# A change to a kernel

A Trainium2 kernel in raw Bass. Each change is traced through the code before it is run; then its result is given, and at the end why.

## The inputs

From the reference program:

~~~python
D_MODEL = 1024
BATCH = 1
SEQ = 512
DEPTH = 1
DEC_BATCH = 8
DEC_SEQ = 8
PAST_LEN = 4096
PAGE_SIZE = 128
POOL_WIDTH = D_MODEL // 2
POOL_WINDOWS = (2, 4, 8, 16)
N_POOL_GROUPS = len(POOL_WINDOWS)
POOL_GROUP = POOL_WIDTH // N_POOL_GROUPS
POOL_HIST = max(POOL_WINDOWS) - 1
N_HEADS = 8
HEAD_DIM = 64
ATTN_WIDTH = N_HEADS * HEAD_DIM
MOBA_BLOCK = 256
MOBA_TOPK = 3
Q_BLOCK = 128
ATTN_SCALE = HEAD_DIM ** -0.5
MIX_IN = POOL_WIDTH + 3 * ATTN_WIDTH
MIX_WIDTH = POOL_WIDTH + ATTN_WIDTH
N_GROUPS = 4
EXPERTS_PER_GROUP = 8
N_EXPERTS = N_GROUPS * EXPERTS_PER_GROUP
EXPERT_TOPK = 2
D_FF_EXPERT = D_MODEL // 2
ROW_BLOCK = 128
EPS = 1e-6
kernel_name = 'hymba_pool_moba_hmoe_step'
_drawn_inputs = setup_inputs
def setup_inputs(seed: int = 0) -> dict:
    key = jax.random.key(seed)
    ks = jax.random.split(key, 32)
    f32 = jnp.float32
    D = D_MODEL
    n_pages = PAST_LEN // PAGE_SIZE
    n_used = DEC_BATCH * n_pages
    n_phys = n_used + max(1, n_used // 4)
    def nrm(k, shape, scale):
        return jax.random.normal(k, shape, f32) * scale
    return {
        'x_prompt': nrm(ks[0], (BATCH, SEQ, D), 1.0),
        'x_sample': nrm(ks[1], (DEC_BATCH, DEC_SEQ, D), 1.0),
        'cache_k': nrm(ks[2], (DEPTH, n_phys, PAGE_SIZE, N_HEADS, HEAD_DIM), 1.0),
        'cache_v': nrm(ks[3], (DEPTH, n_phys, PAGE_SIZE, N_HEADS, HEAD_DIM), 1.0),
        'state_pool': nrm(ks[4], (DEPTH, DEC_BATCH, POOL_HIST, POOL_WIDTH), 1.0),
        'page_table': jax.random.permutation(ks[5], n_phys)[:n_used].reshape(DEC_BATCH, n_pages).astype(jnp.int32),
        'c_prompt': nrm(ks[6], (BATCH, D), 1.0),
        'c_sample': nrm(ks[7], (DEC_BATCH, D), 1.0),
        'w_ada': nrm(ks[8], (DEPTH, D, 6 * D), 0.5 * D ** -0.5),
        'b_ada': nrm(ks[9], (DEPTH, 6 * D), 0.01),
        'g_attn_norm': 1.0 + nrm(ks[10], (DEPTH, D), 0.02),
        'w_in': nrm(ks[11], (DEPTH, D, MIX_IN), D ** -0.5),
        'g_q': 1.0 + nrm(ks[12], (DEPTH, HEAD_DIM), 0.02),
        'g_k': 1.0 + nrm(ks[13], (DEPTH, HEAD_DIM), 0.02),
        'w_pool': nrm(ks[14], (DEPTH, N_POOL_GROUPS, POOL_GROUP, POOL_GROUP), POOL_GROUP ** -0.5),
        'pool_scale': 1.0 + nrm(ks[15], (DEPTH, POOL_WIDTH), 0.02),
        'w_out': nrm(ks[16], (DEPTH, MIX_WIDTH, D), MIX_WIDTH ** -0.5),
        'g_ffn_norm': 1.0 + nrm(ks[17], (DEPTH, D), 0.02),
        'w_group': nrm(ks[18], (DEPTH, D, N_GROUPS), D ** -0.5),
        'b_group': nrm(ks[19], (DEPTH, N_GROUPS), 0.01),
        'w_expert': nrm(ks[20], (DEPTH, D, N_EXPERTS), D ** -0.5),
        'b_expert': nrm(ks[21], (DEPTH, N_EXPERTS), 0.01),
        'w_gate': nrm(ks[22], (DEPTH, N_EXPERTS, D, D_FF_EXPERT), D ** -0.5),
        'w_up': nrm(ks[23], (DEPTH, N_EXPERTS, D, D_FF_EXPERT), D ** -0.5),
        'w_down': nrm(ks[24], (DEPTH, N_EXPERTS, D_FF_EXPERT, D), D_FF_EXPERT ** -0.5),
    }
def setup_inputs(seed=0):
    import zlib
    import numpy as np
    out = dict(_drawn_inputs(seed))
    spreads = {}
    factors = {'cache_v': 3.164,
     'b_ada': 3.716,
     'g_attn_norm': 2.992,
     'g_q': 8.0,
     'g_k': 2.809,
     'pool_scale': 8.0,
     'g_ffn_norm': 5.665,
     'b_group': 8.0,
     'b_expert': 31.433}
    for name, (base, spread) in spreads.items():
        noise = np.random.default_rng([zlib.crc32(name.encode()), seed]).standard_normal(out[name].shape)
        drawn = base * np.exp(spread * noise) if base else spread * noise
        out[name] = jnp.asarray(drawn.astype(out[name].dtype))
    for name, factor in factors.items():
        out[name] = (out[name] * factor).astype(out[name].dtype)
    return out
~~~

## The kernel

This version passes the check below. Parts that the changes do not touch are left out, as marked.

~~~python
import concourse.bass as bass
from concourse import mybir
from contextlib import ExitStack
import numpy as np
D = 1024
NP, NB, NQ = 512, 8, 8
NS = NB * NQ
NT = NP + NS
KT = D // 128
NSEQ = 1 + NB
PW, AW, HD, NH = 512, 512, 64, 8
HIST = 15
PAST, PAGE, BLK, TOPK = 4096, 128, 256, 3
NBLK = PAST // BLK
CH = 512
NCH = PAST // CH
PPC = CH // PAGE
NE, FF = 32, 512
RB = 64
MAXBLK = NE + 2 * NT // RB
NOV = MAXBLK - NE
TT = (NT + 127) // 128
EPS = 1e-6
OFF = -1e30
FLOOR = -3e38
U = 4096
US = HIST + NQ
KVS = 6
UW = HIST + NP + NB * US
def const_layout():
    at, out = 0, {}
    for name, width in (("ident", 128), ("sel", NSEQ), ("heads", 128), ("before", 128), ("causal", NP),
                        ("jbias", BLK), ("blockoff", NBLK), ("newbias", NB // 2 * NS), ("iota", 64),
                        ("share", 4 * 16), ("valid", TT), ("payload", TT * 2), ("thr", 9),
                        ("slopes", NH), ("eps", 1), ("two", NOV // 2), ("ovid", NOV), ("half", 1), ("dump", 1)):
        out[name] = (at, width)
        at += width
    return out, at
def build_kernel(nc, d, o):
    f32, i32, u32 = mybir.dt.float32, mybir.dt.int32, mybir.dt.uint32
    ALU, ACT, AX = mybir.AluOpType, mybir.ActivationFunctionType, mybir.AxisListType
    ds = bass.ds
    ctx = ExitStack()
    with ctx:
        def sb(name, shape, dt=f32):
            return ctx.enter_context(nc.sbuf_tensor(name, shape, dt))
        def sem(name):
            return ctx.enter_context(nc.semaphore(name))
        ring = sb("ring", [128, 6 * U])
        wbuf = sb("wbuf", [128, U])
        xP = wbuf[:, :].rearrange("p (k t) -> p k t", k=KT)
        uxr = sb("uxr", [128, 4 * UW])
# ... lines 53 to 55 left out
        hP, hS = sb("hP", [128, KT, NP]), sb("hS", [128, KT, NS])
# ... lines 57 to 63 left out
        L = big[:, 0:PAST + 128]
        PT = [big[:, PAST + 128 + 512 * i:PAST + 128 + 512 * (i + 1)] for i in range(3)]
# ... lines 66 to 69 left out
        CL, CW = const_layout()
        cst = sb("cst", [128, CW])
        C = {n: cst[:, a:a + w] for n, (a, w) in CL.items()}
# ... lines 73 to 77 left out
        coef = part[:, 256:256 + KT * NSEQ].rearrange("p (k s) -> p k s", s=NSEQ)
# ... lines 79 to 109 left out
        B = [ctx.enter_context(nc.psum_tensor(f"bank{i}", [128, 512], f32)) for i in range(8)]
        h2d = nc.dram_tensor("h2d", (2 * NT, 512), f32, kind="Internal").ap()
        y2 = nc.dram_tensor("y2", (4 * NT, 512), f32, kind="Internal").ap()
# ... lines 113 to 134 left out
        def kv_region(x):
            r_ = x % KVS
            if r_ < 4 or x >= 4 * NCH * 2:
                return ring[:, r_ * 2048:(r_ + 1) * 2048]
            return wbuf[:, (r_ - 4) * 2048:(r_ - 3) * 2048]
        def k_at(x):
            return kv_region(x).rearrange("p (g j s) -> p g j s", g=PPC, j=4)
        def v_at(x):
            return kv_region(x).rearrange("p (g n) -> p g n", g=PPC)
        wo = [ring[:, i * U:(i + 1) * U].rearrange("p (k n) -> p k n", k=4) for i in (4, 3)]
        eslot = [[ring[:, i * U:(i + 1) * U] for i in three] for three in ((1, 2, 0), (5, 3, 4))]
        def chain(eng, sm, start=0):
            n = [0]
            def then(ins):
                n[0] += 1
                ins.then_inc(sm, 1)
                eng.wait_ge(sm, start + n[0])
            return then, n
# ... lines 153 to 161 left out
        def cut(n):
            a = at[0]
            at[0] += n
            assert at[0] <= 2048
            return rs[:, a:a + n]
# ... lines 167 to 201 left out
        def mo(n):
            a = o_[0]
            o_[0] += n
            assert o_[0] <= PAST + 128 + 33 * 64
            return big[:, a:a + n]
        Xg = [mo(512) for _ in range(2)]
        XT = [mo(512) for _ in range(2)]
# ... lines 209 to 217 left out
        NJ = 10
# ... lines 219 to 223 left out
        def sp_pages(ap):
            return nc.values_load_multi_w_load_instructions(
                ap, engines=(mybir.EngineType.SP,), min_val=0, max_val=d["v"].shape[0] - 1,
                skip_runtime_bounds_check_because="a page table names pages of the pool")[1]
# ... lines 228 to 236 left out
        def _(sp):
# ... lines 238 to 241 left out
            sp.dma_start(cst[:, :], d["consts"]).then_inc(s["small"], 16)
            sp.dma_start(wbuf[:, :], d["xP"]).then_inc(s["x_in"], 16)
            sp.dma_start(uxr[:, NT:NT + KT * NS], d["xS"]).then_inc(s["x_in"], 16)
            w_ada, w_in = d["w_ada"], d["w_in"]
# ... lines 246 to 254 left out
            def late_ada(x):
                if x not in late_load:
                    return
                j = late_load.index(x)
                if j in (0, 2):
                    sp.wait_ge(s["zP"], 4 if j == 0 else 8)
                else:
                    sp.wait_ge(s["ada_part"], 4 + late_before[j])
                i = late_slot[j]
                sp.dma_start(ring[:, i * U:(i + 1) * U], w_ada[4 + j]).then_inc(slot_full[i], 16)
            def pair_loads(pr):
                for y in range(4 * NCH):
# ... lines 267 to 271 left out
                    if x == 4:
                        sp.wait_ge(s["h_scaled"], 1 + KT)
                    if x == 64:
                        sp.wait_ge(s["zP"], 12)
# ... lines 276 to 289 left out
                    if x == 68:
                        sp.dma_start(wbuf[:, :], d["xP"]).then_inc(s["xP_back"], 16)
                    if x == 74:
                        sp.wait_ge(s["ypool_out"], 4)
# ... lines 294 to 306 left out
            def load_expert(e, p, blk=None):
                for i, w in enumerate((wg, wu, wd)):
                    if blk is not None:
                        sp.wait_ge(s[("gate_done", "gate_up", "down")[i]], blk + 1)
                    sp.dma_start(eslot[p][i], w[ds(e, 1), :, :].rearrange("a q n -> (a q) n")).then_inc(e_full[p][i], 16)
# ... lines 312 to 346 left out
            for t in range(TT - 1):
                sp.wait_ge(s["final"], NJ + KT * (t + 1))
                sp.dma_start(yT[:, :, 128 * t:128 * t + 128], xP[:, :, 128 * t:128 * t + 128]).then_inc(s["stored"], 16)
            sp.wait_ge(s["final"], NJ + KT * (TT - 1) + 2)
            sp.dma_start(yT[:, :, NP:NT], xS[:, :, :]).then_inc(s["stored"], 16)
# ... lines 352 to 357 left out
        def _(pool):
# ... lines 359 to 363 left out
            pool.wait_ge(s["zeroed"], 3)
            pool.wait_ge(s["h_scaled"], 1 + KT)
            pool.memset(uX[:, :, 0:HIST], 0.0).then_inc(s["zeroed"], 1)
            pool.wait_ge(s["zeroed"], 4)
# ... lines 368 to 393 left out
            for k in range(KT):
                pool.wait_ge(s["h_scaled2"], k + 1)
                pool.tensor_scalar(hP[:, k, :], hP[:, k, :], modT[:, 3 * KT + k, 0:1], None, ALU.add).then_inc(s["h2_ready"], 1)
            pool.wait_ge(s["mixS"], 1)
            pool.tensor_scalar(spread_last[:, 0:64], C["iota"], 2.0, C["half"], ALU.mult, ALU.add).then_inc(s["placed"], 1)
# ... lines 399 to 405 left out
            def gather(p):
                pool.indirect_dma_start(Xg[p], None, h2d, bass.IndirectOffsetOnAxis(gix[p][:, :], 0),
                                        bounds_check=2 * NT - 1, oob_is_err=False).then_inc(gathered[p], 16)
            def stage(dst, column, at):
                pool.sem_inc(s["settle"], 1)
                pool.tensor_copy(dst, column).then_inc(s["list_staged"], 1)
                pool.wait_ge(s["list_staged"], at)
# ... lines 413 to 427 left out
                pool.wait_ge(s["x_turned"], 2 * i + p + 2)
                pool.sem_inc(s["settle"], 1)
                gather(q)
                if last:
                    return
                pool.wait_ge(y_scat[p], 16 * i + 16)
                stage(six[p][:, :], tblS[:, 1, ds(2 * i + p, 1)], 4 * i + (2 * p + 5))
                pool.wait_ge(s["y_out"], 2 * i + p + 3)
                pool.wait_ge(y_scat[1 - p], 16 * i + 16 * (p + 1))
                pool.sem_inc(s["settle"], 1)
                pool.indirect_dma_start(y2, bass.IndirectOffsetOnAxis(six[p][:, :], 0), Yo[p], None,
                                        bounds_check=4 * NT - 1, oob_is_err=False)\
                    .then_inc(y_scat[p], 16)
            pool.wait_ge(s["filled"], 32)
            with pool.Fori(0, n_last) as i:
                for p in range(2):
                    pool_expert(i, p, False)
            pool.tensor_copy(last_two[:, 0:1], tblS[:, 0, ds(2 * n_last + 1, 1)]).then_inc(s["last_spread"], 1)
            pool.tensor_copy(last_two[:, 1:2], wtab[:, ds(2 * n_last + 1, 1)]).then_inc(s["last_spread"], 1)
            pool_expert(n_last, 0, False)
            pool_expert(n_last, 1, True)
        def norm_roots(act, sq_s, sum_s, root_s):
            for k in range(KT):
                act.activation(sq[:, k, 0:NP], xP[:, k, :], ACT.Square)
                act.activation(sq[:, k, NP:NT], xS[:, k, :], ACT.Square).then_inc(sq_s, 1)
            act.wait_ge(sum_s, 2)
            act.activation(rstd[:, 0:NP], B[4][:, :], ACT.Sqrt, scale=1.0 / D, bias=C["eps"])
            act.activation(rstd[:, NP:NT], B[5][:, 0:NS], ACT.Sqrt, scale=1.0 / D, bias=C["eps"]).then_inc(root_s, 1)
        def norm_shift(act, scaled_s, ready_s, shift):
            for k in range(KT):
                act.wait_ge(scaled_s, k + 2)
                act.activation(hP[:, k, :], hP[:, k, :], ACT.Identity, bias=modT[:, shift * KT + k, 0:1])\
                    .then_inc(ready_s, 1)
        def norm_pe(pe, sq_s, sum_s):
            for k in range(KT):
                pe.wait_ge(sq_s, k + 1)
                p_ = pe.matmul(B[4][:, :], ones[:, :], sq[:, k, 0:NP], start=k == 0, stop=k == KT - 1)
                s_ = pe.matmul(B[5][:, 0:NS], ones[:, :], sq[:, k, NP:NT], start=k == 0, stop=k == KT - 1)
            p_.then_inc(sum_s, 1)
            s_.then_inc(sum_s, 1)
        def norm_coef(dve, then, g, scale):
            then(dve.scalar_tensor_tensor(coef, modT[:, scale * KT:(scale + 1) * KT, :], 1.0,
                                          g.unsqueeze(2).to_broadcast([128, KT, NSEQ]), ALU.add, ALU.mult))
        def norm_scale(dve, then, scaled_s, rP, rS, shift):
            h4_ = hS[:, :, :].rearrange("p k (b q) -> p k b q", b=NB)
            then(dve.tensor_tensor(h4_, xS.rearrange("p k (b q) -> p k b q", b=NB),
                                   coef[:, :, 1:NSEQ].unsqueeze(3).to_broadcast([128, KT, NB, NQ]), ALU.mult))
            then(dve.tensor_tensor(hS[:, :, :], hS[:, :, :], rS.unsqueeze(1).to_broadcast([128, KT, NS]), ALU.mult))
            dve.tensor_tensor(h4_, h4_, modT[:, shift * KT:(shift + 1) * KT, 1:NSEQ].unsqueeze(3)
                              .to_broadcast([128, KT, NB, NQ]), ALU.add).then_inc(scaled_s, 1)
            for k in range(KT):
                dve.scalar_tensor_tensor(hP[:, k, :], xP[:, k, :], coef[:, k, 0:1], rP,
                                         ALU.mult, ALU.mult).then_inc(scaled_s, 1)
        pieces = [(qS[:, :, :].rearrange("p j t -> p (j t)"), 0), (kS[:, :, :].rearrange("p j t -> p (j t)"), 1)]
        pieces += [(qP[:, m, :], 0) for m in range(4)] + [(kP[:, m, :], 1) for m in range(4)]
        hsq = [vP[:, 0, 0:256], vP[:, 1, 0:256]] + [vP[:, m, :] for m in range(4)]
        hsq += [ring[:, 4 * U + 512 * m:4 * U + 512 * (m + 1)] for m in range(4)]
        hrt = [vP[:, 2, 0:256], vP[:, 3, 0:256]] + hsq[2:]
        square_at = {28: (2, 3), 32: (4, 5), 46: (6, 7), 48: (8, 9)}
        sum_at = {30: (2, 3), 34: (4, 5), 50: (6, 7), 52: (8, 9)}
        root_at = {31: (2, 3), 35: (4, 5), 51: (6, 7), 53: (8, 9)}
        norm_at = {38: 2, 39: 3, 40: 4, 41: 5, 55: 6, 56: 7, 57: 8, 58: 9}
        hbank = [B[3], B[2], B[5], B[3], B[7], B[3], B[5], B[7], B[5], B[3]]
        pool_at = {16: 0, 18: 1, 20: 2, 24: 3}
        pairs = [(j, i) for j in range(4) for i in range(4)]
        zbank = [B[6], B[5], B[6], B[5]]
        z_at = {1: (0, 2), 3: (0, 3), 6: (1, 0), 11: (1, 1), 15: (1, 2), 17: (1, 3), 26: (2, 0), 35: (2, 1),
                37: (2, 2), 39: (2, 3), 47: (3, 0), 55: (3, 1), 58: (3, 2), 59: (3, 3)}
        ypool_at = {63: 0, 64: 1, 65: 2, 66: 3}
        step_at = {g: x for x, g in enumerate((68, 69, 70, 71, 72, 73, 74, 75, 76, 77, 78, 80, 81, 82, 83, 84, 86, 87, 88, 89, 90,
                                               91, 92, 93, 95, 96, 97, 99, 100, 101, 102, 103, 104, 105, 106))}
        lower_at = {73: (0,), 75: (1,), 77: (2,), 79: (3, 4), 96: (5,), 99: (6,), 103: (7,)}
        mix_at = {107: (0,), 109: (1,), 110: (2,), 111: (3, 4), 113: (5,), 116: (6,), 119: (7,)}
        square2_at = {108: 0, 110: 1, 111: 2, 112: 3, 113: 4, 114: 5, 117: 6, 120: 7}
        sum2_at = {110: 0, 112: 1, 113: 2, 114: 3, 115: 4, 116: 5, 118: 6, 120: 7}
        def scored_by(g):
            return 2 * sum(1 for h, x in step_at.items() if h <= g and x % 2 == 0 and x < 32)
        def valued_by(g):
            return sum(1 for h, x in step_at.items() if h <= g and x % 2 == 0 and x >= 4)
        def lowered_by(g):
            return sum(len(ms) for h, ms in lower_at.items() if h <= g)
        def head_sums_by(g):
            return 2 + 2 * sum(1 for h in sum_at if h <= g)
        @block.scalar
        def _(act):
            act.wait_ge(s["small"], 64)
            act.wait_ge(s["zeroed"], 3)
            act.activation(scT[:, 0:KT * NSEQ], cT, ACT.Silu).then_inc(s["silu"], 1)
            act.wait_ge(s["x_in"], 32)
            norm_roots(act, s["squared"], s["sums"], s["rooted"])
            for u in range(4):
                act.wait_ge(s["ada_part"], u + 1)
                act.activation((part[:, :], part2)[u % 2], B[u % 2][:, :], ACT.Copy).then_inc(s["ada_copied"], 1)
            norm_shift(act, s["h_scaled"], s["h_ready"], 0)
            act.wait_ge(s["zP"], 1)
            act.activation(uX[:, 0, HIST:HIST + NP], B[7][:, :], ACT.Copy).then_inc(s["zP_out"], 1)
            def head_square(i):
                x = pieces[i][0]
                act.activation(hsq[i][:, 0:x.shape[1]], x, ACT.Square).then_inc(s["hsq"], 1)
            def head_root(i):
                w = pieces[i][0].shape[1]
                act.wait_ge(s["hsum"], i + 1)
                act.activation(hrt[i][:, 0:w], hbank[i][:, 0:w], ACT.Sqrt, scale=1.0 / HD, bias=C["eps"])\
                    .then_inc(s["hroot"], 1)
            act.wait_ge(s["zS_out"], 1)
            head_square(0)
            head_root(0)
            act.wait_ge(s["zS_out"], 4)
            head_square(1)
            act.wait_ge(s["placed"], 4)
            act.wait_ge(s["zP"], 2)
            act.activation(uX[:, 1, HIST:HIST + NP], B[4][:, :], ACT.Copy).then_inc(s["zP_out"], 1)
            def act_pair(pr, point):
                act.wait_ge(s["o_sum"], pr + 1)
                for c in range(NCH):
                    point(32 * pr + 2 * c)
                    act.wait_ge(s["s_out"], NCH * pr + c + 3)
                    if c >= 4:
                        act.wait_ge(s["g_summed"], NCH * pr + c - 1)
                    for n in range(2):
                        ins = act.activation(unused[2 * (c % 4) + n], B[c % 2][:, BLK * n:BLK * (n + 1)], ACT.Copy,
                                             accum_out=gsum[:, 2 * c + n:2 * c + n + 1])
                    ins.then_inc(s["g_summed"], 1)
                    point(32 * pr + 2 * c + 1)
                act.wait_ge(s["exp_bias"], pr + 1)
                def turned_out(g):
                    act.wait_ge(s["turned"], 8 * pr + g + 2)
                    if g >= 3:
                        act.wait_ge(s["kv_used"], KVS + 32 * pr + 16 + 2 * (g - 3) + 2)
                    act.activation(PT[g % 3], B[g % 2][:, :], ACT.Copy).then_inc(s["turned_out"], 1)
                    if g:
                        for n in range(2):
                            point(32 * pr + 16 + 2 * (g - 1) + n)
# ... lines 561 to 622 left out
            def turned_out_p(f):
                e, h = divmod(f, 2)
                i = pairs[e][1]
                act.wait_ge(s["p_turned"], f + 1)
                if e >= 2:
                    act.wait_ge(s["p_valued"], e - 1)
                act.activation(pPT[e % 2][h][:, 0:i + 1, :], B[7][:, 0:128 * (i + 1)].rearrange("p (t q) -> p t q", q=128),
                               ACT.Copy).then_inc(s["p_turned_out"], 1)
            def prompt_out(g):
# ... lines 632 to 650 left out
                if g in square2_at:
                    m = square2_at[g]
                    act.wait_ge(s["res1"], KT + m + 1)
                    if m >= 2:
                        act.wait_ge(s["sq_summed"], m - 1)
                    act.activation(sqt[m % 2], xP[:, m, :], ACT.Square).then_inc(s["squared2"], 1)
                if g == 122:
                    act.wait_ge(s["sums2"], 1)
                    act.activation(rms2[:, :], B[2][:, 0:4], ACT.Sqrt, scale=1.0 / D, bias=C["eps"]).then_inc(s["rooted2"], 1)
            def beside(g):
                projected_out(g)
                prompt_out(g)
# ... lines 663 to 676 left out
            def tok_out(t):
                r = min(128, NT - 128 * (t // 2))
                act.wait_ge(s["h2_turn"], t + 1)
                act.activation(h2tok[0:r, t // 2, 512 * (t % 2):512 * (t % 2) + 512], B[t % 2][0:r, :], ACT.Copy)\
                    .then_inc(s["h2_out"], 1)
            def tok_store(t):
                r = min(128, NT - 128 * t)
                act.wait_ge(s["h2_out"], 2 * t + 2)
                act.dma_start(h2d[256 * t:256 * t + 2 * r, :].rearrange("(p h) n -> p (h n)", h=2),
                              h2tok[0:r, t, :]).then_inc(s["h2_stored"], 16)
# ... lines 687 to 718 left out
        def _(dve):
# ... lines 720 to 723 left out
            def ada_add(u, bank):
                dve.wait_ge(s["ada_cols"], u + 1)
                dve.tensor_tensor(modT[:, 4 * u:4 * u + 4, :], bank[:, 0:4 * NSEQ].rearrange("p (c s) -> p c s", s=NSEQ),
                                  bcol[:, 4 * u:4 * u + 4].unsqueeze(2).to_broadcast([128, 4, NSEQ]), ALU.add)\
                    .then_inc(s["ada_done"], 1)
# ... lines 729 to 731 left out
            norm_coef(dve, then, g1, 1)
            norm_scale(dve, then, s["h_scaled"], rstd[:, 0:NP], rstd[:, NP:NT], 0)
            dve.wait_ge(s["h_scaled"], 1 + KT)
            then(dve.tensor_scalar(gq, gq, HD ** -0.5, None, ALU.mult))
            then(dve.memset(qst, 0.0))
            then(dve.memset(L[:, PAST:PAST + 128], 0.0))
            def z_copied(n_):
                dve.wait_ge(s["zS"], n_ + 1)
                dve.tensor_copy(zst[n_], B[5 + n_][:, :]).then_inc(s["zS_copied"], 1)
            def z_turned(n_):
                dve.wait_ge(s["zS_turned"], n_ + 1)
                return B[n_][:, :].rearrange("p (c h t) -> p c h t", c=4, h=2)
# ... lines 744 to 747 left out
            def head_norm(i):
                x, which = pieces[i]
                r = hrt[i][:, 0:x.shape[1]]
                dve.wait_ge(s["hroot"], i + 1)
                then(dve.reciprocal(r, r))
                dve.scalar_tensor_tensor(x, x, (gq, gk)[which], r, ALU.mult, ALU.mult).then_inc(s["normed"], 1)
# ... lines 754 to 756 left out
            PER = 10
# ... lines 758 to 767 left out
                def new_keys():
                    dve.wait_ge(s["new_scored"], pr + 1)
                    dve.wait_ge(s["newT"], pr + 1)
                    dve.tensor_tensor_reduce(L[:, PAST:PAST + NS], B[3][:, 0:NS], nb[:, ds(pr, 1), :].rearrange("p a t -> p (a t)"),
                                             1.0, FLOOR, ALU.add, ALU.max, nmax).then_inc(s["new_out"], 1)
# ... lines 773 to 833 left out
            def beside(x):
                if x in cols_at:
                    ada_add(4 + cols_at[x], B[7])
                if x in pool_at:
                    pooling(pool_at[x])
                if x in norm_at:
                    head_norm(norm_at[x])
            def prompt_softmax(g):
                if step_at.get(g, 32) < 32:
# ... lines 843 to 848 left out
                    for h in range(2):
                        lgt, z = plog[e % 2][h][:, 0:w], 6 * (e % 2) + h
                        if x % 2 == 0:
# ... lines 852 to 854 left out
                            dve.scalar_tensor_tensor(lgt, C["causal"][:, NP - w:NP], C["slopes"][:, 2 * j + h:2 * j + h + 1],
                                                     B[5 + h][:, 0:w], ALU.mult, ALU.add).then_inc(s["p_logits"], 1)
                            dve.wait_ge(s["p_logits"], 2 * e + h + 1)
                            dve.tensor_reduce(pst[:, z:z + 1], lgt, AX.X, ALU.max, negate=True).then_inc(s["p_neg"], 1)
                        else:
                            dve.wait_ge(s["p_exp"], 2 * e + h + 1)
# ... lines 861 to 886 left out
                if g == 122:
                    dve.wait_ge(s["rooted2"], 1)
                    then(dve.reciprocal(rms2[:, :], rms2[:, :]))
                    dve.tensor_tensor(spread.rearrange("p (t n) -> p t n", t=4), C["ident"].unsqueeze(1).to_broadcast([128, 4, 128]),
                                      rms2[:, :].unsqueeze(2).to_broadcast([128, 4, 128]), ALU.mult).then_inc(s["rms_spread"], 1)
                if g in (124, 125):
# ... lines 893 to 895 left out
                    for k in range(4 * (g - 124), 4 * (g - 123)):
                        dve.scalar_tensor_tensor(hP[:, k, :], xP[:, k, :], coef[:, k, 0:1], B[5][:, :],
                                                 ALU.mult, ALU.mult).then_inc(s["h_scaled2"], 1)
            def both(g):
                beside(g)
                prompt_softmax(g)
            for pr in range(4):
                dve_pair(pr, both)
            then(dve.tensor_tensor(halves, C["ident"][:, 0:36], C["ident"][:, 64:100], ALU.add))
            dve.wait_ge(s["mixS_turned"], 1)
            zt = B[3][:, :].rearrange("p (c h b q) -> p c h b q", c=4, h=2, b=NB)
# ... lines 907 to 914 left out
            then(dve.tensor_tensor(h4_, xS.rearrange("p k (b q) -> p k b q", b=NB),
                                   coef[:, :, 1:NSEQ].unsqueeze(3).to_broadcast([128, KT, NB, NQ]), ALU.mult))
            dve.wait_ge(s["sqS_done"], 1)
            dve.tensor_reduce(sumS, sqS.rearrange("p k t -> p t k"), AX.X, ALU.add).then_inc(s["sumS_ready"], 1)
# ... lines 919 to 970 left out
            NTH = 9
# ... lines 972 to 1015 left out
            named = B[5][:, 0:MAXBLK]
            free, scat, back = (hP[:, 2, MAXBLK * i:MAXBLK * (i + 1)] for i in range(3))
            dve.tensor_scalar(back, named, 2.0 * NT + 1, -2.0 * NT, ALU.is_gt, ALU.mult)
            then(dve.tensor_scalar(free, named, 1.0, C["dump"], ALU.is_lt, ALU.mult))
# ... lines 1020 to 1038 left out
            def dve_expert(i, p):
                dve.wait_ge(s["silu_ready"], 2 * i + p + 1)
                dve.tensor_tensor(aa[p], gs[p], B[2][:, 0:256], ALU.mult).then_inc(s["act_ready"], 1)
                dve.wait_ge(s["down"], 2 * i + p + 1)
                dve.wait_ge(y_scat[p], 16 * i + 16)
                dve.tensor_copy(Yo[p], B[4 + p][:, :]).then_inc(s["y_out"], 1)
# ... lines 1045 to 1053 left out
            def combine(t):
                r = min(128, NT - 128 * t)
                dve.wait_ge(y_back[t], 32)
                dve.wait_ge(s["weighted"], t + 1)
                dve.scalar_tensor_tensor(yc[t % 2][0:r, :], yb[t][1][0:r, :], wts[0:r, 1, t:t + 1], yc[t % 2][0:r, :],
                                         ALU.mult, ALU.add).then_inc(s["combined"], 1)
            def join_sample(f, bank, need):
                add = part[:, 0:4 * NS].rearrange("p (k b q) -> p k b q", k=4, b=NB)
                if need is not None:
                    dve.wait_ge(s["final"], need)
                then(dve.tensor_tensor(
                    add, bank.rearrange("p k (b q) -> p k b q", b=NB),
                    modT[:, 5 * KT + 4 * f:5 * KT + 4 * f + 4, 1:NSEQ].unsqueeze(3).to_broadcast([128, 4, NB, NQ]), ALU.mult))
                dve.tensor_tensor(xS[:, 4 * f:4 * f + 4, :], xS[:, 4 * f:4 * f + 4, :],
                                  part[:, 0:4 * NS].rearrange("p (k t) -> p k t", k=4), ALU.add).then_inc(s["final"], 1)
            dve.wait_ge(s["ada_done"], 14)
            for c in range(4):
                for h in range(2):
                    k = 4 * h + c
                    dve.wait_ge(s["c_turned"], 2 * c + h + 1)
                    dve.scalar_tensor_tensor(xP[:, k, :], join_bank[c][h][:, :], modT[:, 5 * KT + k, 0:1], xP[:, k, :],
                                             ALU.mult, ALU.add).then_inc(s["final"], 1)
            for f in range(2):
# ... lines 1077 to 1080 left out
            for t in range(TT):
                if t < TT - 1:
                    combine(t + 1)
                for f in range(2):
                    dve.wait_ge(s["c_turned"], NJ + 2 * t + f + 1)
                    bank = B[2 * (t % 2) + f]
                    if t < TT - 1:
                        for k in range(4 * f, 4 * f + 4):
                            x = xP[:, k, 128 * t:128 * t + 128]
                            dve.scalar_tensor_tensor(x, bank[:, (k % 4) * 128:(k % 4) * 128 + 128], modT[:, 5 * KT + k, 0:1], x,
                                                     ALU.mult, ALU.add).then_inc(s["final"], 1)
# ... lines 1092 to 1095 left out
        def _(pe):
# ... lines 1097 to 1099 left out
            pe.sem_inc(s["turned"], 1)
            pe.sem_inc(s["turned_out"], 1)
            pe.sem_inc(s["newT"], 1)
            pe.sem_inc(s["o_sum"], 1)
            pe.sem_inc(s["o_scaled"], 1)
            pe.sem_inc(s["oT_out"], 1)
            pe.sem_inc(s["y_out"], 2)
            pe.wait_ge(s["zeroed"], 3)
            pe.wait_ge(s["silu"], 1)
            norm_pe(pe, s["squared"], s["sums"])
            def ada_part(bank, w):
                for k in range(KT):
                    j = k % 4
                    last = pe.matmul(bank[32 * j:32 * j + 32, :], scT[:, NSEQ * k:NSEQ * k + 32], w[:, k, :], start=k < 4, stop=k >= 4)
                last.then_inc(s["ada_part"], 1)
            def columns(u):
                pe.wait_ge(s["ada_copied"], u + 1)
                pe.wait_ge(s["ada_done"], u + 1)
                for c in range(4):
                    last = pe.matmul(B[2 + u % 2][:, NSEQ * c:NSEQ * (c + 1)], (part[:, :], part2)[u % 2][:, 128 * c:128 * c + 128],
                                     C["sel"], start=True, stop=True)
                last.then_inc(s["ada_cols"], 1)
            for u in range(4):
                pe.wait_ge(slot_full[u], 16)
                ada_part(B[u % 2], slot[u])
                if u:
                    columns(u - 1)
            columns(3)
            def pool_tile(m, bank, k):
                return pe.matmul(bank[:, :], slot[4][:, k, 128 * m:128 * m + 128], hP[:, k, :], start=k == 0, stop=k == KT - 1)
            pe.wait_ge(s["h_scaled"], 1)
            pe.wait_ge(slot_full[4], 16)
            for k in range(KT):
                pe.wait_ge(s["h_ready"], k + 1)
                last = pool_tile(0, B[7], k)
            last.then_inc(s["zP"], 1)
            def sample_z(n, ks):
                for k in ks:
                    for h, i in enumerate(((0, 1), (3, 2))[n]):
                        last = pe.matmul(B[5 + n][64 * h:64 * h + 64, :], hS[:, k, :], slot[win_slot[i]][:, k, :],
                                         start=k == 0, stop=k == KT - 1)
                return last
            def turn_z(n):
                pe.wait_ge(s["zS_copied"], n + 1)
                for c in range(4):
                    last = pe.transpose(B[n][:, 128 * c:128 * c + 128], zst[n][:, 128 * c:128 * c + 128], C["ident"])
                last.then_inc(s["zS_turned"], 1)
            pe.wait_ge(slot_full[5], 16)
            sample_z(0, range(KT)).then_inc(s["zS"], 1)
            pe.wait_ge(slot_full[2], 32)
            pe.wait_ge(slot_full[3], 32)
            sample_z(1, range(3))
            turn_z(0)
            sample_z(1, range(3, 7))
            def head_sum(i):
                w = pieces[i][0].shape[1]
                pe.wait_ge(s["hsq"], i + 1)
                if i in (5, 8, 9):
                    pe.wait_ge(s["hroot"], 8 if i > 5 else 4)
                if i in (4, 7):
                    pe.wait_ge(s["ada_done"], 2 + 4 + (4 if i == 4 else 6))
                pe.matmul(hbank[i][:, 0:w], C["heads"], hsq[i][:, 0:w], start=True, stop=True).then_inc(s["hsum"], 1)
            head_sum(0)
            sample_z(1, (7,)).then_inc(s["zS"], 1)
            for k in range(4):
                pool_tile(1, B[4], k)
            turn_z(1)
            for k in range(4, KT):
                last = pool_tile(1, B[4], k)
            last.then_inc(s["zP"], 1)
            def pe_pair(pr, point):
                pe.wait_ge(s["q_staged"], pr + 1)
                if pr:
                    pe.wait_ge(s["hroot"], head_sums_by(32 * pr - 1))
                if valued_by(32 * pr - 1):
                    pe.wait_ge(s["p_stored"], valued_by(32 * pr - 1))
                def new_scores():
                    for j in range(4):
                        for i in range(2):
                            last = pe.matmul(B[3][32 * j:32 * j + 32, 0:NS], qst[:, i, j, :], kS[:, j, :], start=i == 0, stop=i == 1)
                    last.then_inc(s["new_scored"], 1)
# ... lines 1181 to 1198 left out
                def values(p, i, rhs, first, final):
                    for j in range(4):
                        last = pe.matmul(B[4][32 * j:32 * j + 32, 128 * i:128 * i + 128], p[:, 32 * j:32 * j + 32],
                                         rhs[:, 128 * j:128 * j + 128], start=first, stop=final)
                    return last
                def chunk_values(g):
                    if g == 0:
                        pe.wait_ge(s["o_scaled"], pr + 1)
                        pe.matmul(B[4][:, 0:256], C["ident"], L[:, PAST + 64:PAST + 128].unsqueeze(1).to_broadcast([128, 4, 64]),
                                  start=True, stop=False)
                    pe.wait_ge(s["turned_out"], 8 * pr + g + 2)
                    for i in range(2):
# ... lines 1211 to 1216 left out
                for g in range(8):
# ... lines 1218 to 1220 left out
                    for t in range(4):
                        a = (4 * g + t) * 128
                        last = pe.transpose(B[g % 2][:, 128 * t:128 * t + 128], L[:, a:a + 128], C["ident"])
                    last.then_inc(s["turned"], 1)
                    if g:
# ... lines 1226 to 1228 left out
                if pr == 3:
                    pe.wait_ge(s["rooted2"], 1)
                pe.transpose(B[2][:, 128:256], L[:, PAST:PAST + 128], C["ident"]).then_inc(s["newT"], 1)
                chunk_values(7)
                pe.wait_ge(s["newT_out"], pr + 1)
# ... lines 1234 to 1236 left out
                pe.wait_ge(s["o_scaled"], pr + 2)
                pe.transpose(B[2][:, 256:384], On[:, 0:128], C["ident"])
                pe.transpose(B[2][:, 368:496], On[:, 128:256], C["ident"]).then_inc(s["oT"], 1)
            pe.wait_ge(s["h_ready"], KT)
            def project(x):
                if x == 0:
                    head_sum(1)
                if x in cols_at:
                    j = cols_at[x]
                    pe.wait_ge(s["ada_copied"], 4 + 2 * j + 2)
                    for i in range(4):
                        last = pe.matmul(B[7][:, NSEQ * i:NSEQ * (i + 1)], late_parts[i // 2][:, 128 * (i % 2):128 * (i % 2) + 128],
                                         C["sel"], start=True, stop=True)
                    last.then_inc(s["ada_cols"], 1)
                if x in late_at:
# ... lines 1252 to 1266 left out
                if x in ypool_at:
# ... lines 1268 to 1276 left out
                    if g % 2:
                        pe.wait_ge(s["new_out"], x // 32 + 1)
                    pe.matmul(B[5 + g % 2][:, :], wpool[:, g, :], uX[:, g, HIST:HIST + NP], start=True, stop=True)
                    pe.matmul(B[7 - 4 * (g % 2)][:, 0:NS], wpool[:, g, :], uxs[:, g, :, HIST:US], start=True, stop=True)\
                        .then_inc(s["ypool"], 1)
                if x in z_at:
# ... lines 1283 to 1290 left out
                    for k in range(KT):
                        if i < 3:
                            last = pe.matmul(zbank[m][:, :], zw[:, k, 128 * m:128 * m + 128], hP[:, k, :],
                                             start=k == 0, stop=k == KT - 1)
                        else:
                            last = pe.matmul(zbank[m][:, :], hP[:, k, 128 * m:128 * m + 128], zw[:, k, :],
                                             start=k == 0, stop=k == KT - 1)
                    last.then_inc(s["zP"], 1)
            def turn_p(f):
                e, h = divmod(f, 2)
                i = pairs[e][1]
                pe.wait_ge(s["p_prob"], f + 1)
                if f:
                    pe.wait_ge(s["p_turned_out"], f)
                for t in range(i + 1):
                    last = pe.transpose(B[7][:, 128 * t:128 * t + 128], plog[e % 2][h][:, 128 * t:128 * t + 128], C["ident"])
                last.then_inc(s["p_turned"], 1)
            def prompt_part(g):
                if g in step_at:
# ... lines 1310 to 1325 left out
                    if x % 2 == 0 and x // 2 < 16:
# ... lines 1327 to 1336 left out
                        for h in range(2):
                            pe.matmul(B[5 + h][:, 0:128 * (i + 1)], qP[64 * h:64 * h + 64, j, 128 * i:128 * i + 128],
                                      kP[64 * h:64 * h + 64, j, 0:128 * (i + 1)], start=True, stop=True).then_inc(s["p_scores"], 1)
                for m in lower_at.get(g, ()):
                    if m == 0:
# ... lines 1342 to 1357 left out
                if g == 121:
                    pe.wait_ge(s["sq_summed"], KT)
                    pe.wait_ge(s["oT_out"], 7)
                    for t in range(4):
                        last = pe.matmul(B[2][:, t:t + 1], sqa[:, 128 * t:128 * t + 128], ones[:, 0:1], start=True, stop=True)
                    last.then_inc(s["sums2"], 1)
                if g == 123:
# ... lines 1365 to 1369 left out
                    pe.wait_ge(s["res1"], 2 * KT)
                    pe.matmul(B[5][:, :], ones[:, :], spread, start=True, stop=True).then_inc(s["rms_out"], 1)
            def pe_beside(g):
                project(g)
                prompt_part(g)
# ... lines 1375 to 1382 left out
            def route_part(k):
                pe.wait_ge(s["h2_ready"], k + 1)
                return pe.matmul(B[6][64 * (k % 2):64 * (k % 2) + 64, :], wrt[:, k, :], hP[:, k, :], start=k < 2, stop=k >= KT - 2)
            for k in range(2):
                route_part(k)
            pe.wait_ge(s["mixS_copied"], 1)
            for c in range(4):
                last = pe.transpose(B[3][:, 128 * c:128 * c + 128], zoS[:, 128 * c:128 * c + 128], C["ident"])
            last.then_inc(s["mixS_turned"], 1)
            for k in range(2, KT):
                last = route_part(k)
            last.then_inc(s["route_parts"], 1)
            pe.wait_ge(s["sumS_ready"], 1)
            pe.matmul(B[2][:, NS:2 * NS], ones[:, :], sumS, start=True, stop=True).then_inc(s["sumS_out"], 1)
            pe.wait_ge(s["route_copied"], 1)
            for t in range(4):
                last = pe.matmul(B[4][:, 36 * t:36 * t + 36], zr[:, 128 * t:128 * t + 128], halves, start=True, stop=True)
            last.then_inc(s["route_scores"], 1)
            pe.wait_ge(s["h2S_ready"], 1)
# ... lines 1402 to 1405 left out
            pe.wait_ge(s["routeS_copied"], 1)
            pe.matmul(B[4][0:NS, 144:180], zr[:, NP:NT], halves, start=True, stop=True).then_inc(s["route_scoresS"], 1)
            def tok(k, t):
                return hP[:, k, 128 * t:128 * t + 128] if t < 4 else hS[:, k, :]
            def turn_tok(t):
                r = min(128, NT - 128 * (t // 2))
                if t >= 2:
                    pe.wait_ge(s["h2_out"], t - 1)
                for k in range(4):
                    last = pe.transpose(B[t % 2][0:r, 128 * k:128 * k + 128], tok(4 * (t % 2) + k, t // 2), C["ident"])
                last.then_inc(s["h2_turn"], 1)
# ... lines 1417 to 1420 left out
            pe.matmul(B[7][:, 0:32 * TT], C["before"], hotm.rearrange("p t e -> p (t e)"), start=False, stop=True)
            pe.matmul(B[7][:, 32 * TT:32 * TT + 32], ones[:, :], cnt[:, TT, :], start=True, stop=True).then_inc(s["ranked"], 1)
            def last_columns(j, bank, halves_):
                pe.wait_ge(s["ada_copied"], 4 + 2 * j + 2)
                for i in range(4):
                    last = pe.matmul(bank[:, NSEQ * i:NSEQ * (i + 1)], halves_[i // 2][:, 128 * (i % 2):128 * (i % 2) + 128],
                                     C["sel"], start=True, stop=True)
                last.then_inc(s["ada_cols"], 1)
# ... lines 1429 to 1433 left out
            def list_sum(bank, c):
                for x in range(2 * TT):
                    for h in range(2):
                        last = pe.matmul(bank[64 * h:64 * h + 64, 0:MAXBLK], rows[:, x, :], blks[:, x, c, :],
                                         start=x == 0, stop=x == 2 * TT - 1)
                return last
# ... lines 1440 to 1446 left out
            def turn_rows(p):
                for c in range(4):
                    last = pe.transpose(B[0][:, 128 * c:128 * c + 128], Xg[p][:, 128 * c:128 * c + 128], C["ident"])
                last.then_inc(s["x_turned"], 1)
# ... lines 1451 to 1491 left out
            for c in range(4):
                if c == 3:
                    pe.wait_ge(s["final"], 2)
                for h in range(2):
                    pe.matmul(join_bank[c][h][:, :], Yo[1][64 * h:64 * h + 64, 128 * c:128 * c + 128],
                              spread_last[64 * h:64 * h + 64, 0:NP], start=True, stop=True).then_inc(s["c_turned"], 1)
            pe.wait_ge(s["final"], 4)
            for c in range(4):
# ... lines 1500 to 1516 left out
def constants():
    lay, width = const_layout()
    c = np.zeros((128, width), np.float32)
    def put(name, a):
        at, w = lay[name]
        c[:a.shape[0], at:at + w] = a.reshape(a.shape[0], -1)
# ... lines 1523 to 1538 left out
    put("iota", np.tile(np.arange(64), (128, 1)))
    t = np.arange(16)
    put("share", np.tile(np.concatenate([1.0 / np.minimum(t + 1, 2 << g) for g in range(4)]), (128, 1)))
# ... lines 1542 to 1544 left out
    put("thr", np.tile(RB * (np.arange(9) + 1), (128, 1)))
    put("slopes", np.tile(2.0 ** -(np.arange(NH) + 1.0), (128, 1)))
    put("eps", np.full((128, 1), EPS))
    put("two", np.tile(2 * np.arange(NOV // 2), (128, 1)))
    put("half", p[:, None] // RB - 2)
    put("dump", np.full((128, 1), 8 * NT))
    put("ovid", np.tile(np.arange(NOV), (128, 1)))
    return c
def kernel(**inputs):
# ... lines 1554 to 1564 left out
    def tiles(w):
        e, r, n = w.shape
        return cc(w.reshape(e, r // 128, 128, n).transpose(0, 2, 1, 3)).reshape(e, 128, r // 128 * n)
    def units(w):
        return tiles(cc(w.reshape(w.shape[0], -1, 512).transpose(1, 0, 2)))
# ... lines 1570 to 1583 left out
    d = {n: nc.dram_tensor(f"in_{n}", v.shape, _mybir.dt.from_np(v.dtype), kind="ExternalInput").ap() for n, v in arr.items()}
    o = {n: nc.dram_tensor(f"out_{n}", sh, _mybir.dt.float32, kind="ExternalOutput").ap() for n, sh in outs.items()}
# ... lines 1586 to 1594 left out
~~~

## The check

Each version is built for the chip and then run in the instruction-level simulator with its race detector on. The run must end, and the outputs must be finite and agree with the reference within bounds. A version can fail by a data race, a semaphore race, a deadlock, NaN or inf, wrong values, a read of memory that it has not written, or a refusal by the build. The simulator fills memory that was never written with NaN and refuses most reads of bytes that still belong to an earlier tile. The race detector takes semaphore waits and drains, with what follows from them, as order. Queue order serves between TensorE's matmuls and transposes, except in the row-tile case below; on another engine it does not order a compute instruction's write after an earlier compute instruction's read, whatever the distance. It also counts as data races, when nothing orders them, two engines on one PSUM bank and 32-partition quadrant, reads included; two matmuls from different row tiles of one tiling mode into one bank and quadrant; and two Pool instructions in which different Q7 cores both read or both write the same 16 partitions, the cores being counted from each operand's start partition. A wait on an engine's compute instruction covers its earlier compute instructions. Most reads of SBUF or PSUM bytes last written under another tensor's name are refused, padding included.

## Change 1, to the kernel above

~~~diff
--- before.py
+++ after.py
@@ -455,7 +455,7 @@
             act.activation(rstd[:, NP:NT], B[5][:, 0:NS], ACT.Sqrt, scale=1.0 / D, bias=C["eps"]).then_inc(root_s, 1)
         def norm_shift(act, scaled_s, ready_s, shift):
             for k in range(KT):
-                act.wait_ge(scaled_s, k + 2)
+                act.wait_ge(scaled_s, k + 1)
                 act.activation(hP[:, k, :], hP[:, k, :], ACT.Identity, bias=modT[:, shift * KT + k, 0:1])\
                     .then_inc(ready_s, 1)
         def norm_pe(pe, sq_s, sum_s):
@@ -470,14 +470,14 @@
                                           g.unsqueeze(2).to_broadcast([128, KT, NSEQ]), ALU.add, ALU.mult))
         def norm_scale(dve, then, scaled_s, rP, rS, shift):
             h4_ = hS[:, :, :].rearrange("p k (b q) -> p k b q", b=NB)
+            for k in range(KT):
+                dve.scalar_tensor_tensor(hP[:, k, :], xP[:, k, :], coef[:, k, 0:1], rP,
+                                         ALU.mult, ALU.mult).then_inc(scaled_s, 1)
             then(dve.tensor_tensor(h4_, xS.rearrange("p k (b q) -> p k b q", b=NB),
                                    coef[:, :, 1:NSEQ].unsqueeze(3).to_broadcast([128, KT, NB, NQ]), ALU.mult))
             then(dve.tensor_tensor(hS[:, :, :], hS[:, :, :], rS.unsqueeze(1).to_broadcast([128, KT, NS]), ALU.mult))
             dve.tensor_tensor(h4_, h4_, modT[:, shift * KT:(shift + 1) * KT, 1:NSEQ].unsqueeze(3)
                               .to_broadcast([128, KT, NB, NQ]), ALU.add).then_inc(scaled_s, 1)
-            for k in range(KT):
-                dve.scalar_tensor_tensor(hP[:, k, :], xP[:, k, :], coef[:, k, 0:1], rP,
-                                         ALU.mult, ALU.mult).then_inc(scaled_s, 1)
         pieces = [(qS[:, :, :].rearrange("p j t -> p (j t)"), 0), (kS[:, :, :].rearrange("p j t -> p (j t)"), 1)]
         pieces += [(qP[:, m, :], 0) for m in range(4)] + [(kP[:, m, :], 1) for m in range(4)]
         hsq = [vP[:, 0, 0:256], vP[:, 1, 0:256]] + [vP[:, m, :] for m in range(4)]
@@ -520,6 +520,7 @@
                 act.activation((part[:, :], part2)[u % 2], B[u % 2][:, :], ACT.Copy).then_inc(s["ada_copied"], 1)
             norm_shift(act, s["h_scaled"], s["h_ready"], 0)
             act.wait_ge(s["zP"], 1)
+            act.wait_ge(s["h_scaled"], 1 + KT)
             act.activation(uX[:, 0, HIST:HIST + NP], B[7][:, :], ACT.Copy).then_inc(s["zP_out"], 1)
             def head_square(i):
                 x = pieces[i][0]
@@ -1127,7 +1128,8 @@
             columns(3)
             def pool_tile(m, bank, k):
                 return pe.matmul(bank[:, :], slot[4][:, k, 128 * m:128 * m + 128], hP[:, k, :], start=k == 0, stop=k == KT - 1)
-            pe.wait_ge(s["h_scaled"], 1)
+            for _ in range(5):
+                pe.matmul(B[6][:, :], C["ident"], C["causal"], start=True, stop=True)
             pe.wait_ge(slot_full[4], 16)
             for k in range(KT):
                 pe.wait_ge(s["h_ready"], k + 1)
@@ -1145,6 +1147,7 @@
                     last = pe.transpose(B[n][:, 128 * c:128 * c + 128], zst[n][:, 128 * c:128 * c + 128], C["ident"])
                 last.then_inc(s["zS_turned"], 1)
             pe.wait_ge(slot_full[5], 16)
+            pe.wait_ge(s["h_scaled"], 1 + KT)
             sample_z(0, range(KT)).then_inc(s["zS"], 1)
             pe.wait_ge(slot_full[2], 32)
             pe.wait_ge(slot_full[3], 32)
~~~

### Trace

1. The hunks in order.
 - `norm_shift`: the wait on `scaled_s` drops from `k + 2` to `k + 1`.
 - `norm_scale`: the eight `hP` products move ahead of the three `hS` operations.
 - ACT: a wait `h_scaled >= 1 + KT` is added before the first `uX` copy.
 - PE: `wait_ge(s["h_scaled"], 1)` goes, and five matmuls of `C["ident"]` by `C["causal"]` into B[6] come in.
 - PE: a wait `h_scaled >= 1 + KT` is added before `sample_z(0, ...)`.

2. Count of `h_scaled`. Each `hP` product increments once (8), and the last `hS` operation once, total 9 as before. After the change product k brings the value to k + 1. ACT at k = 0 waits for 1, at k = 4 for 5, at k = 7 for 8. Each is exactly the product whose `hP[:, k, :]` it rewrites. All increments come from DVE, whose queue is strict FIFO by the Trainium skill's tensor engine page, and a wait on an instruction covers its earlier ones. No other increment of this semaphore is printed, so the count has one source.

3. Do the products read `coef` or `rstd` too early, now that two `then` waits no longer precede them? `coef` is written in `norm_coef` inside `then(...)`, which waits for completion before the first product issues. That wait also covers every earlier DVE instruction. The preparation of `rstd` is in left-out lines before it; if on DVE, it is covered. The Trainium skill's vector page warns that a same-engine read after write needs such a semaphore, and `norm_coef` has one. The ACT bias reads `modT` columns 0..7, written by DVE's `ada_add` for u = 0 and 1, ahead of `norm_coef`; `h_scaled >= 1` covers them.

4. The `hS` chain. Operation one writes `h4_` and waits; operation two multiplies by `rS` and waits; operation three adds and brings `h_scaled` to 9. The `then` count is unchanged, since the products use another semaphore. The following `dve.wait_ge(s["h_scaled"], 1 + KT)` is met by operation three.

5. Who reads `hS`? `sample_z(0, ...)` uses `hS[:, k, :]` as stationary operand. The old guard `h_scaled >= 1` would now mean only `hP[:, 0, :]`. The new guard is 9, placed right before it, and covers operation three. `sample_z(1, ...)` is later on PE. Could PE wait for ever? DVE needs nothing from PE between `norm_coef` and the ninth increment, so no cycle forms.

6. Who may overwrite inputs of the late `hS` operations? They read `xS`, which is `uxr[:, NT:...]`, plus `coef` inside `part`, `rstd`, and, besides `hS` itself, `modT` in operation three.
 - ACT formerly left `norm_shift` with 9 seen, now with 8. Its next write is `uX[:, 0, HIST:HIST + NP]`, possibly over `uxr`; the added wait for 9 precedes it, and precedes all later ACT writes, including any into `part`.
 - Pool's `memset(uX[:, :, 0:HIST], 0.0)` waits for `1 + KT`.
 - SP's load at `x == 4`, which reuses `wbuf` holding `xP`, waits for `1 + KT`.
 - `zP` = 1 no longer implies 9; its printed consumer is ACT, with the new wait. SP's late load uses `zP >= 4`. The second `zP` increment already comes after PE's wait for 9, so 4 implies it.
 - SP lines 246 to 254 are left out; nothing is inferred from them.

7. The five new matmuls. Operands: [128, 128] stationary and [128, 512] moving, fp32 in SBUF; the output is 512 fp32, one bank. Are the constants loaded? PE waited for `silu`, which ACT raises after `small >= 64`; the `cst` DMA increments `small`, and `columns` already reads `C["sel"]` from the same tensor. `c` begins as `np.zeros((128, width))`, so every row is written. The `causal` put is left out; the passing code multiplies and adds it into logits.

8. Does B[6] collide? Before this point PE uses B[0] to B[5], ACT reads B[0], B[1], B[4], B[5], and DVE reads B[2] and B[3]. The first printed later use is `sample_z(1, ...)`, K = 128 over all rows, with `start=k == 0` for each 64-partition half, replacing old data. DVE reads B[6] only in `z_copied(1)` after `zS >= 2`, which covers the dummies. Those matmuls share full row coverage, so TensorE order serves.

9. Did the removed wait protect B[7] or B[5]? `pool_tile(0, B[7], 0)` still waits for `h_ready >= 1`, which implies `h_scaled >= 1`. B[5] was read by ACT's Sqrt, which is earlier on ACT than `h_ready`; closed.

10. Other calls of the helpers: the second normalisation uses inline products with `h_scaled2` and Pool additions awaiting `k + 1`, untouched by the reorder.

11. Forecast: every moved read has a matching wait. The riskiest access is PE's read of `hS` in `sample_z(0, ...)`, closed by the added `pe.wait_ge(s["h_scaled"], 1 + KT)`; next comes the `uX` copy over the `uxr` bytes, closed by ACT's added wait. The extra matmuls leave data that is overwritten unread. The version is expected to pass, with a small residue for left-out SP lines.

Verdict before the run: it passes the check (chance of passing: 91 in 100).

### Result

The version passed the check. It also gave the right result on a Trainium2 chip.

## Why change 1 passed

A near version failed with a data race:

~~~text
RaceCondition: Single-core race (core 0)
WRITE(uxr) without proper synchronization with prior op READ(uxr) which is DVE instruction #16, but this WRITE is only synchronized with DVE instructions through #14.
Prior Instruction I-5190 : DVE TensorTensor wait:S[dve]>=3 out=[dt.float32@hS_set:[[512, 128], [1, 512]]] in=[dt.float32@hS_set:[[512, 128], [1, 512]], dt.float32@uxr_set+512:[[2844, 128], [0, 8], [1, 64]]] op=AluOpType.mult  update:S[dve]++1
Current Instruction I-4435 : ACT Activation wait:S[zP]>=1 out=[dt.float32@uxr_set+15:[[2844, 128], [1, 512]]] in=[dt.float32@bank7_set:[[512, 128], [1, 512]], 0, 1, 0] func=ActivationFunctionType.Copy  update:S[zP_out]++1
~~~

From that version to this one:

~~~diff
--- before.py
+++ after.py
@@ -521,4 +521,5 @@
             norm_shift(act, s["h_scaled"], s["h_ready"], 0)
             act.wait_ge(s["zP"], 1)
+            act.wait_ge(s["h_scaled"], 1 + KT)
             act.activation(uX[:, 0, HIST:HIST + NP], B[7][:, :], ACT.Copy).then_inc(s["zP_out"], 1)
             def head_square(i):
~~~

After the reorder, the three `hS` operations come last, and the second multiplies by `rS`, which is `rstd[:, NP:NT]`. ACT's last wait in `norm_shift` is now `h_scaled >= 8`, met by the eighth `hP` product. PE's first `zP` follows `h_ready >= 8`, so it too proves only those products. The next ACT instruction writes `uX[:, 0, HIST:HIST + NP]`.

The near version lacks `act.wait_ge(s["h_scaled"], 1 + KT)`. Its message names the pair: the DVE multiply reads `uxr_set+512` for 64 columns, while ACT writes `uxr_set+15` for 512 columns, that is 15 to 526. Columns 512 to 526 are shared. The message says the write is ordered only through DVE #14, likely the last product, and the read is #16, the second `hS` operation. The added wait needs the ninth increment, which the third `hS` operation gives, so #16 is covered. Before the change, `k + 2` reached 9 and gave the same order.

The rule comes from the check's text and the message: a write by another engine needs a semaphore wait that covers the earlier read. PE's read of `hS` has its own wait for 9 before `sample_z(0, ...)`.

The trace in hindsight. The forecast was right. Step 6 decided it: it paired the late `hS` operations' inputs, `rstd` included, with the `uX` copy and closed the pair by the added wait. It wrote "possibly over `uxr`"; the message settles this, with columns 512 to 526 shared with `rstd`.

Step 8 is false in "DVE reads B[6] only in `z_copied(1)`": the prompt softmax also reads `B[5 + h]`, which is B[6] at h = 1. That read comes later, after PE has rewritten the bank, so the close of the five dummy matmuls stands.

Step 3 rested on left-out lines for the preparation of `rstd` and the `ada_add` calls, step 6 for some SP loads, and step 7 for the `causal` constant. The pass meets these doubts for this version.

To carry over. When a reorder moves other operations behind the ones that a semaphore threshold used to follow, recount what each lowered or inherited wait now proves, and check that every later write over the moved operations' inputs waits for the new last increment.
